# A change to a kernel

A Trainium2 kernel in Tile for eight cores. Each change is traced through the code before it is run; then its result is given, and at the end why.

## The inputs

From the reference program:

~~~python
D_MODEL = 2048
BATCH = 1
SEQ = 256
DEPTH = 1
DIFF_HEADS = 8
DIFF_HEAD_DIM = 64
DIFF_V_DIM = 2 * DIFF_HEAD_DIM
DIFF_WIDTH = DIFF_HEADS * DIFF_V_DIM
SWA_Q_HEADS = 16
SWA_KV_HEADS = 4
SWA_GROUP = SWA_Q_HEADS // SWA_KV_HEADS
SWA_HEAD_DIM = 64
SWA_WIDTH = SWA_Q_HEADS * SWA_HEAD_DIM
SWA_KV_WIDTH = SWA_KV_HEADS * SWA_HEAD_DIM
WINDOW = 128
Q_BLOCK = 128
D_FF = 5504
NORM_EPS = 1e-6
N_BRANCHES = 2
NEG_INF = -1e30
COL_SIZES = (DIFF_WIDTH, DIFF_WIDTH, DIFF_WIDTH, SWA_WIDTH, SWA_KV_WIDTH, SWA_KV_WIDTH, N_BRANCHES * D_MODEL)
IN_COLS = DIFF_WIDTH * 3 + SWA_WIDTH + 2 * SWA_KV_WIDTH + N_BRANCHES * D_MODEL
kernel_name = "hybrid_diffattn_swa_sink_gated_macaron"
_drawn_inputs = setup_float32
def setup_float32(seed: int = 0) -> dict:
    key = jax.random.key(0)
    ks = jax.random.split(key, 20)
    f32 = jnp.float32
    def w(k, shape, fan_in):
        return jax.random.normal(k, shape, f32) * (fan_in ** -0.5)
    def gain(k, dim):
        return 1.0 + 0.02 * jax.random.normal(k, (DEPTH, dim), f32)
    return {
        "x": jax.random.normal(ks[0], (BATCH, SEQ, D_MODEL), f32),
        "ffn1_norm_pre": gain(ks[1], D_MODEL),
        "ffn1_w_in": w(ks[2], (DEPTH, D_MODEL, 2 * D_FF), D_MODEL),
        "ffn1_w_out": w(ks[3], (DEPTH, D_FF, D_MODEL), D_FF),
        "ffn1_norm_post": gain(ks[4], D_MODEL),
        "mix_norm_pre": gain(ks[5], D_MODEL),
        "w_in": w(ks[6], (DEPTH, D_MODEL, IN_COLS), D_MODEL),
        "diff_lambda": 0.1 * jax.random.normal(ks[7], (DEPTH, 4, DIFF_HEAD_DIM), f32),
        "diff_subln": gain(ks[8], DIFF_V_DIM),
        "swa_sinks": 0.5 * jax.random.normal(ks[9], (DEPTH, SWA_Q_HEADS), f32),
        "w_branch_diff": w(ks[10], (DEPTH, DIFF_WIDTH, D_MODEL), DIFF_WIDTH),
        "w_branch_swa": w(ks[11], (DEPTH, SWA_WIDTH, D_MODEL), SWA_WIDTH),
        "w_out": w(ks[12], (DEPTH, D_MODEL, D_MODEL), D_MODEL),
        "mix_norm_post": gain(ks[13], D_MODEL),
        "ffn2_norm_pre": gain(ks[14], D_MODEL),
        "ffn2_w_in": w(ks[15], (DEPTH, D_MODEL, 2 * D_FF), D_MODEL),
        "ffn2_w_out": w(ks[16], (DEPTH, D_FF, D_MODEL), D_FF),
        "ffn2_norm_post": gain(ks[17], D_MODEL),
    }
def setup_float32(seed=0):
    import zlib
    import numpy as np
    out = dict(_drawn_inputs(seed))
    spreads = {}
    factors = {'ffn1_norm_pre': 3.036,
     'ffn1_norm_post': 4.606,
     'diff_subln': 11.218,
     'swa_sinks': 17.708,
     'mix_norm_post': 10.917,
     'ffn2_norm_pre': 18.579,
     'ffn2_norm_post': 117.278}
    for name, (base, spread) in spreads.items():
        noise = np.random.default_rng([zlib.crc32(name.encode()), seed]).standard_normal(out[name].shape)
        drawn = base * np.exp(spread * noise) if base else spread * noise
        out[name] = __import__('jax').numpy.asarray(drawn.astype(out[name].dtype))
    for name, factor in factors.items():
        out[name] = (out[name] * factor).astype(out[name].dtype)
    return out
def setup_inputs():
    return {k: jnp.asarray(v).astype(jnp.bfloat16) for k, v in setup_float32(0).items()}
~~~

## The kernel

This version passes the check below. Parts that the changes do not touch are left out, as marked.

~~~python
import math
import numpy as np
import concourse.bass as bass
from concourse import mybir
BF = mybir.dt.bfloat16
F32 = mybir.dt.float32
ACT = mybir.ActivationFunctionType
OP = mybir.AluOpType
AX = mybir.AxisListType
ET = mybir.EngineType
P = 128
NKT = 16
def pos(k):
    return (k % 2) * 8 + k // 2
DFF = 688
NJ = 6
EPS = 1e-6
ALL8 = ("core_a", "core_b", "hbm")
def input_shard_spec():
    return {
        "ffn1_w_out": (None, ALL8, None),
        "ffn2_w_out": (None, ALL8, None),
        "w_branch_diff": (None, None, ALL8),
        "w_branch_swa": (None, None, ALL8),
        "w_out": (None, ALL8, None),
        "swa_sinks": (None, ALL8),
    }
# ... lines 28 to 53 left out
def _own_sel():
    import ml_dtypes
    c = np.zeros((8, P, 16), np.float32)
    for r in range(8):
        for t in range(16):
            c[r, 16 * r + t, t] = 1.0
    return c.reshape(8 * P, 16).astype(ml_dtypes.bfloat16)
def kernel(tc, ins, outs):
    nc = tc.nc
    pid = nc.partition_id()
# ... lines 64 to 74 left out
    ):
        def pa(dtype=F32):
            return ps.tile([P, 512 if dtype == F32 else 1024], dtype, tag="a", bufs=6, name="pa")
        def po(dtype=F32):
            return ps.tile([P, 512 if dtype == F32 else 1024], dtype, tag="o", bufs=2, name="po")
        loads = []
        def ld(out, in_, depth=None):
            d = nc.sync.dma_start(out=out, in_=in_)
            if depth is not None and len(loads) >= depth:
                tc.add_manual_dep(d.ins, loads[-depth].ins.name,
                                  mybir.DependencyInfo(mybir.DependencyClass.Sync, mybir.DependencyReason.DATA),
                                  reason="bounded load queue")
            loads.append(d)
        cbf = per.tile([P, 1296], BF, name="cbf")
        graw = per.tile([80, 128], BF, name="graw")
        xr = [per.tile([P, 2048], BF, name=f"xr{h}") for h in range(2)]
        W1 = [per.tile([P, 2, 640], BF, name=f"w1_{k}") for k in range(NKT)]
        WR = per.tile([P, NKT, 2, 64], BF, name="wr")
        W2 = [per.tile([P, 2048], BF, name=f"w2_{j}") for j in range(NJ)]
        bias = per.tile([P, 3, 256], F32, name="bias")
        own = per.tile([P, 16], BF, name="own")
        subln = per.tile([P, 128], BF, name="subln")
        lamr = per.tile([P, 256], BF, name="lamr")
        snk = per.tile([P, 2], BF, name="snk")
        WM = [per.tile([P, 4, 1152], BF, name=f"wm{g}") for g in range(4)]
        WO = per.tile([P, 2, 2048], BF, name="wo")
        gains = per.tile([P, 96], F32, name="gains")
        gperm = per.tile([P, 96], F32, name="gperm")
        gpp = per.tile([P, 2, 16], F32, name="gpp")
        gfin = per.tile([P, 256], BF, name="gfin")
        XT = [per.tile([P, NKT, P], BF, name=f"xt{h}") for h in range(2)]
        RB = [per.tile([P, P], F32, name=f"rb{h}") for h in range(2)]
        RR0 = [per.tile([P, 1], F32, name=f"rr{h}") for h in range(2)]
        XRES = [per.tile([P, NKT, 16], F32, name=f"xres{h}") for h in range(2)]
        identf = per.tile([P, P], F32, name="identf")
        onesf = per.tile([P, P], F32, name="onesf")
        modf = per.tile([P, P], F32, name="modf")
        cst = per.tile([P, 4], F32, name="cst")
        KT = per.tile([P, 2, 2, P], BF, name="kt_all")
        QZ = [per.tile([P, 4, P], BF, name=f"qz{h}") for h in range(2)]
        VV = per.tile([P, 2, 192], BF, name="vv")
        GT = [per.tile([P, 4, P], F32, name=f"gt{h}") for h in range(2)]
        RCV = [per.tile([P, 2048], BF, name=f"rcv{h}") for h in range(2)]
        HB = [per.tile([P, 2048], BF, name=f"hb{h}") for h in range(2)]
        OBT = [per.tile([P, 2048], BF, name=f"ob{h}") for h in range(2)]
        RBX = [[per.tile([P, P], F32, name=f"rbx{s}{h}") for h in range(2)] for s in range(2)]
        OB = [t[:].rearrange("p (r f) -> p r f", r=8) for t in OBT]
        FB = HB
        YP = xr
        WB = [XT[i][:].rearrange("p k t -> p (k t)").rearrange("p (r c) -> p r c", r=8) for i in range(2)]
        ident, ones, sel = cbf[:, 0:128], cbf[:, 128:256], cbf[:, 256:272]
        selc = cbf[:, 272:1296].rearrange("p (c m) -> p c m", c=8)
        wz = per.tile([P, 512], BF, name="wz")
        nc.vector.memset(wz[:], 0.0)
        def warm(n):
            o = po()
            for _ in range(n):
                nc.tensor.matmul(o[:], wz[:, 0:P], wz[:], start=True, stop=True)
        nc.scalar.dma_start(out=graw[0:16, :], in_=ins["ffn1_norm_pre"][0, :].rearrange("(k d) -> k d", k=16))
        ld(cbf[:, 0:272], cbf_d[:, 0:272])
        for q in range(2):
            ld(xr[0][:, q * 1024:(q + 1) * 1024], x[0, 0:128, q * 1024:(q + 1) * 1024])
        for i, n in enumerate(["ffn1_norm_post", "mix_norm_pre", "mix_norm_post", "ffn2_norm_pre"]):
            nc.scalar.dma_start(out=graw[16 * i + 16:16 * i + 32, :], in_=ins[n][0, :].rearrange("(k d) -> k d", k=16))
        nc.scalar.preload_act_table_set("natural_log_exp_and_others")
        nc.gpsimd.memset(WR[:, :, :, 48:64], 0.0)
        for h in range(2):
            nc.gpsimd.memset(QZ[h][:].rearrange("p a t -> p (a t)"), 0.0)
        def load_w1(name, depth, mid=None):
            src = ins[name][0].rearrange("k (g c) -> k g c", g=2)
            rs = ins[name][0].rearrange("(k p) (g c) -> p k g c", p=P, g=2)
            for k in range(NKT):
                if depth is None:
                    ld(W1[k][:], src[k * P:(k + 1) * P, :, bass.ds(pid * DFF, 640)])
                else:
                    for g in range(2):
                        ld(W1[k][:, g, :], src[k * P:(k + 1) * P, g, bass.ds(pid * DFF, 640)], depth)
                if mid and k in mid:
                    mid[k]()
                if k in (10, 12):
                    g = (k - 10) // 2
                    ld(WR[:, :, g, 0:48], rs[:, :, g, bass.ds(pid * DFF + 640, 48)], depth)
        def load_w2(name, depth):
            w = 1024 if depth is None else 512
            for q in range(2048 // w):
                for j in range(NJ):
                    n = min(P, DFF - j * P)
                    cs = slice(q * w, q * w + w)
                    ld(W2[j][:n, cs], ins[name][0, j * P:j * P + n, cs], depth)
        def load_x1():
            ld(xr[1][:], x[0, 128:256, :])
            ld(own[:], own_d[bass.ds(pid * P, P), :])
        load_w1("ffn1_w_in", None, {1: load_x1})
        load_w2("ffn1_w_out", None)
        ld(lamr[:], ins["diff_lambda"].rearrange("o a d -> o (a d)").broadcast_to([P, 256]))
        ld(snk[:], ins["swa_sinks"][0:1, :].broadcast_to([P, 2]))
        ld(subln[:], ins["diff_subln"][0:1, :].broadcast_to([P, 128]))
        wi = ins["w_in"][0]
        half = pid // 2
        D, DG, DB = 4, 3, 4
        def load_qkv():
            for g in range(4):
                rows = wi[g * 512:(g + 1) * 512, :].rearrange("(k p) c -> p k c", p=P)
                for k in range(4):
                    ld(WM[g][:, k, 0:512].rearrange("p (s c) -> p s c", s=4),
                       rows[:, k, 0:4096].rearrange("p (s c) -> p s c", s=4)[:, :, bass.ds(pid * 128, 128)], D)
                for s in range(2):
                    ld(WM[g][:, :, 512 + 64 * s:576 + 64 * s], rows[:, :, bass.ds(half * 64 + (4096 + 256 * s), 64)], D)
        def load_gates():
            for g in range(4):
                rows = wi[g * 512:(g + 1) * 512, :].rearrange("(k p) c -> p k c", p=P)
                for s in range(2):
                    ld(WM[g][:, :, 640 + 256 * s:896 + 256 * s],
                       rows[:, :, bass.ds(pid * 256 + (4608 + 2048 * s), 256)], DG)
        def load_small():
            ld(bias[:].rearrange("p a b -> p (a b)"), bias_d[bass.ds(pid * P, P), :], D)
        def load_branch():
            for i, n in enumerate(["w_branch_diff", "w_branch_swa"]):
                for q in range(4):
                    ld(WB[i][:, 2 * q:2 * q + 2, :], ins[n][0, 256 * q:256 * q + 256, :].rearrange("(k p) c -> p k c", p=P), DB)
            for q in range(4):
                for j in range(2):
                    ld(WO[:, j, q * 512:(q + 1) * 512], ins["w_out"][0, j * P:(j + 1) * P, q * 512:(q + 1) * 512], DB)
        def load_late_small():
            ld(cbf[:, 272:1296], cbf_d[:, 272:1296], D)
            for c in range(8):
                ld(gfin[16 * c:16 * c + 16, :], ins["ffn2_norm_post"][0:1, 256 * c:256 * c + 256].broadcast_to([16, 256]), D)
# ... lines 202 to 204 left out
        GN = {n: i for i, n in enumerate(["pre1", "post1", "prem", "postm", "pre2"])}
        G1 = gains[:, 0:16]
        def gq(n):
            return gperm[:, 16 * GN[n]:16 * GN[n] + 16]
        for i, v in enumerate([EPS, math.log(0.5), math.log(0.8)]):
            nc.vector.memset(cst[:, i:i + 1], v)
        LB = {1.0: 0.0, 0.5: cst[:, 1:2], 0.8: cst[:, 2:3]}
        def rpow(dst, src, n, post):
            nc.scalar.activation(dst, src, ACT.Ln, bias=cst[:, 0:1], scale=1.0 / n)
            nc.scalar.activation(dst, dst, ACT.Exp, bias=LB[post], scale=-0.5)
        def sigm(dst, src):
            nc.vector.tensor_scalar(src, src, -43.0, None, OP.max)
            nc.scalar.activation(dst, src, ACT.Exp, scale=-1.0)
            nc.scalar.activation(dst, dst, ACT.Ln, bias=1.0)
            nc.scalar.activation(dst, dst, ACT.Exp, scale=-1.0)
# ... lines 220 to 223 left out
        def gains_rest():
            gp = po(BF)
            nc.tensor.transpose(gp[:, 0:80], graw[:], ident[0:80, 0:80])
            nc.vector.tensor_copy(gains[:, 16:80], gp[:, 16:80])
            nc.vector.tensor_copy(gperm[:, 0:80].rearrange("p (n j c) -> p n j c", n=5, j=2), gains[:, 0:80].rearrange("p (n c j) -> p n j c", n=5, j=2))
            nc.vector.tensor_tensor(gpp[:, 0, :], gq("post1"), gq("prem"), OP.mult)
            nc.vector.tensor_tensor(gpp[:, 1, :], gq("postm"), gq("pre2"), OP.mult)
# ... lines 231 to 241 left out
        def stage0_ss(h):
            ss = wk.tile([P, 1], F32, name="ss0")
            nc.scalar.activation(WO[:, h, :], xr[h][:], ACT.Square, accum_out=ss[:])
            rpow(RR0[h][:], ss[:], 2048, 1.0)
            return ss
        def stage0_s(h):
            dg = wk.tile([P, P], F32, bufs=1, name="dg")
            nc.vector.tensor_scalar(dg[:], identf[:], RR0[h][:], None, OP.mult)
            rp = po()
            nc.tensor.matmul(rp[:, 0:128], onesf[:], dg[:], start=True, stop=True)
            nc.scalar.copy(RB[h][:], rp[:, 0:128])
            op_ = po()
            for k in range(NKT):
                nc.tensor.matmul(op_[:, pos(k) * 16:(pos(k) + 1) * 16], xr[h][:, k * P:(k + 1) * P], own[:], start=True, stop=True)
            nc.scalar.copy(XRES[h][:].rearrange("p k t -> p (k t)"), op_[:, 0:256])
        class FfnIn:
            def __init__(self, xsrc):
                self.x = xsrc
                self.b = [pa() for _ in range(3)]
            def k(self, k):
                for t in range(10):
                    nc.tensor.matmul(
                        self.b[t // 4][:, (t % 4) * P:(t % 4 + 1) * P], W1[k][:, t % 2, (t // 2) * P:(t // 2 + 1) * P], self.x(k),
                        start=(k == 0 and t % 4 == 0), stop=(k == NKT - 1), skip_group_check=True)
            def rem(self):
                for k in range(NKT):
                    nc.tensor.matmul(self.b[2][:, 2 * P:3 * P], WR[:, k].rearrange("p g c -> p (g c)"), self.x(k),
                                     start=False, stop=(k == NKT - 1), skip_group_check=True)
            def silu(self, rb):
                hT = wk.tile([P, NJ, P], BF, tag="hT", name="hT")
                parts = []
                for b in range(2):
                    v = self.b[b][:].rearrange("p (j g t) -> p j g t", j=2, g=2)
                    parts.append((v[:, :, 0, :], v[:, :, 1, :], hT[:, 2 * b:2 * b + 2, :], P, 2))
                v = self.b[2][:].rearrange("p (j t) -> p j t", j=4)
                parts.append((v[:, 0:1, :], v[:, 1:2, :], hT[:, 4:5, :], P, 1))
                parts.append((v[0:48, 2:3, :], v[64:112, 2:3, :], hT[0:48, 5:6, :], 48, 1))
                self.hT = hT
                def fin(i, g1, th):
                    gg, uu, hh, n, c = parts[i]
                    nc.vector.tensor_tensor(th[:n], th[:n], g1[:n], OP.mult)
                    nc.vector.tensor_tensor(hh, uu, th[:n], OP.mult)
                prev = None
                for i, (gg, uu, hh, n, c) in enumerate(parts):
                    g1 = wk.tile([P, c, P], F32, tag=f"g1{i}", bufs=1, name="g1")
                    th = wk.tile([P, c, P], F32, tag=f"th{i}", bufs=1, name="th")
                    nc.vector.tensor_tensor(g1[:n], gg, rb[:n, :].unsqueeze(1).broadcast_to([n, c, P]), OP.mult)
                    sigm(th[:n], g1[:n])
                    if prev:
                        fin(*prev)
                    prev = (i, g1, th)
                    yield
                fin(*prev)
                yield
        with tc.collective(replica_groups=G8, shared_outs=[t[:] for t in [*RCV, *HB, *OBT, *RBX[0], *RBX[1]]], sems=26) as cc:
            sems = list(cc.sems)
            def send(dst, src, **kw):
                s = sems.pop(0)
                inc = cc.remote_dma_broadcast_einops(dst, src, remote_sem=s, **kw)
                cc.wait_inc(s, inc, acquire=[dst])
            def project(h, lhs, rhs, nk, rr, alloc):
                yp = YP[h]
                sc = rr if rr is not None else 1.0
                for c in range(8):
                    cs = slice(c * 256, c * 256 + 256)
                    o = alloc()
                    for j in range(nk):
                        nc.tensor.matmul(o[:, 0:256], lhs(j), rhs(j)[:, cs], start=(j == 0), stop=(j == nk - 1))
                        if j < nk - 1:
                            yield
                    if c % 2 == 0:
                        nc.vector.tensor_scalar(yp[:, cs], o[:, 0:256], sc, None, OP.mult)
                    else:
                        nc.scalar.mul(yp[:, cs], o[:, 0:256], sc)
                    if c in (3, 7):
                        hs = slice((c - 3) * 256, (c + 1) * 256)
                        send(RCV[h][:, hs], yp[:, hs], rearrange="R (S p) f -> S (R p) f")
                    yield
            def ffn_out(h, hT, rr):
                def kk(j):
                    return min(P, DFF - j * P)
                return project(h, lambda j: hT[:kk(j), j, :], lambda j: W2[j][:kk(j), :], NJ, rr, pa)
            def colsum(src):
                sq = wk.tile([P, 256], BF, tag="sq", name="sq")
                nc.scalar.activation(sq[:], src, ACT.Square)
                return sq
            def colsum_mm(sq):
                sp = pa()
                for k in range(NKT):
                    nc.tensor.matmul(sp[:, 0:16], ones, sq[:, k * 16:(k + 1) * 16], start=(k == 0), stop=(k == NKT - 1))
                return sp
            def b16(v):
                return v.unsqueeze(1).broadcast_to([P, NKT, 16])
            def bk(v):
                return v.unsqueeze(2).broadcast_to([P, NKT, 16])
            RRX = {}
            def chain(s, h, post, pre, scale):
                rcv = RCV[h]
                xgp = wk.tile([P, NKT, 16], F32, tag="xgp", name="xgp")
                nc.gpsimd.tensor_tensor(xgp[:], XRES[h][:], bk(gq(pre)), OP.mult)
                yield
                yt = pa()
                for k in range(NKT):
                    nc.tensor.matmul(yt[:, pos(k) * 16:(pos(k) + 1) * 16], rcv[:, k * P:(k + 1) * P], sel, start=True, stop=True)
                y3 = yt[:, 0:256].rearrange("p (k t) -> p k t", k=NKT)
                sq = colsum(yt[:, 0:256])
                yg = wk.tile([P, NKT, 16], F32, tag="yg", bufs=1, name="yg")
                nc.vector.tensor_tensor(yg[:], y3, bk(gpp[:, s, :]), OP.mult)
                yx = wk.tile([P, NKT, 16], F32, tag="yx", bufs=1, name="yx")
                nc.vector.tensor_tensor(yx[:], y3, bk(gq(post)), OP.mult)
                yield
                sp = colsum_mm(sq)
                r = wk.tile([P, 16], F32, tag="r", name="r")
                rpow(r[:], sp[:, 0:16], 2048, scale)
                nc.vector.tensor_tensor(yg[:], yg[:], b16(r[:]), OP.mult)
                hn = wk.tile([P, NKT, 16], BF, tag="hn", name="hn")
                nc.vector.tensor_tensor(hn[:], yg[:], xgp[:], OP.add)
                send(HB[h][:].rearrange("p (r f) -> p r f", r=8), hn[:].rearrange("p k t -> p (k t)"), repeat="R p f -> S p R f")
                nc.vector.tensor_tensor(yx[:], yx[:], b16(r[:]), OP.mult)
                nc.vector.tensor_tensor(XRES[h][:], yx[:], XRES[h][:], OP.add)
                sq2 = colsum(XRES[h][:].rearrange("p k t -> p (k t)"))
                yield
                sp2 = colsum_mm(sq2)
                r2 = wk.tile([P, 16], F32, tag="r2", name="r2")
                rpow(r2[:], sp2[:, 0:16], 2048, 1.0)
                send(RBX[s][h][:].rearrange("p (r f) -> p r f", r=8), r2[:], repeat="R p f -> S p R f")
                yield
                rp = pa()
                nc.tensor.matmul(rp[:, 0:1], RBX[s][h][0:1, :], onesf[0:1, 0:1], start=True, stop=True)
                rr = wk.tile([P, 2], F32, tag=f"rrx{s}", name="rr")
                nc.scalar.copy(rr[:, 0:1], rp[:, 0:1])
                nc.scalar.mul(rr[:, 1:2], rp[:, 0:1], 0.125)
                RRX[s, h] = rr
                yield
            def final_res(h):
                xt = pa()
                for j in range(2):
                    nc.tensor.transpose(xt[:, j * P:(j + 1) * P], XRES[h][:, j * 8:(j + 1) * 8, :].rearrange("p k t -> p (k t)"), identf[:])
                xf = wk.tile([P, NKT, 16], F32, tag="xgp", name="xf")
                nc.scalar.copy(xf[:].rearrange("p k t -> p (k t)"), xt[:, 0:256])
                return xf
            def final_norm(h, xf):
                rcv = RCV[h]
                yt = pa()
                for c in range(8):
                    nc.tensor.matmul(yt[:, 0:256], selc[:, c, :], rcv[:, c * 256:(c + 1) * 256], start=(c == 0), stop=(c == 7))
                jq = wk.tile([P, 256], BF, tag="sq", name="jq")
                sf = wk.tile([P, 1], F32, tag="sf", name="sf")
                nc.scalar.activation(jq[:], yt[:, 0:256], ACT.Square, accum_out=sf[:])
                yg = wk.tile([P, 256], F32, tag="yg", bufs=1, name="ygf")
                nc.vector.tensor_tensor(yg[:], yt[:, 0:256], gfin[:], OP.mult)
                yield
                sp = pa()
                nc.tensor.matmul(sp[:, 0:1], modf[:], sf[:], start=True, stop=True)
                r = wk.tile([P, 1], F32, tag="rf", name="rf")
                rpow(r[:], sp[:, 0:1], 2048, 0.5)
                xff = xf[:].rearrange("p k t -> p (k t)")
                fb3 = FB[h][:].rearrange("p (q c f) -> p q c f", q=2, c=8)
                od3 = out[0, h * P:(h + 1) * P, :].rearrange("t (c q f) -> t q c f", c=8, q=2)
                for q in range(2):
                    fs = slice(q * 128, q * 128 + 128)
                    xo = wk.tile([P, 128], BF, tag=f"xo{q}", name="xo")
                    nc.vector.scalar_tensor_tensor(xo[:], yg[:, fs], r[:], xff[:, fs], OP.mult, OP.add)
                    send(FB[h][:, q * 1024:(q + 1) * 1024], xo[:], repeat="R (c t) f -> S (R t) (c f)", sizes={"c": 8})
                    nc.sync.dma_start(out=od3[:, q], in_=fb3[:, q])
                yield
            def hsrc(h):
                return lambda k: HB[h][:].rearrange("p (r f) -> p r f", r=8)[:, :, pos(k) * 16:(pos(k) + 1) * 16]
            def wm(k):
                return WM[k // 4][:, k % 4, :]
            def mix_unit(o, col, h):
                hs = hsrc(h)
                for k in range(NKT):
                    nc.tensor.matmul(o, wm(k)[:, col:col + P], hs(k), start=(k == 0), stop=(k == NKT - 1))
                    if k == 7:
                        yield
            QV = {}
            def qkv(h):
                for br, (ck, cq) in enumerate(((128, 0), (512, 384))):
                    qk = pa()
                    QV[h, br] = qk
                    yield from mix_unit(qk[:, 0:P], ck, h)
                    yield
                    yield from mix_unit(qk[:, P:2 * P], cq, h)
                    nc.scalar.copy(QZ[h][0:64, 2 * br, :], qk[0:64, P:2 * P])
                    nc.scalar.copy(QZ[h][64:128, 2 * br + 1, :], qk[64:128, P:2 * P])
                    if br == 1:
                        vt = wk.tile([P, 2, P], BF, tag="vt", name="vt")
                        QV[h, 3] = vt
                        nc.scalar.copy(vt[64:128, 1, :], qk[64:128, 0:P])
                    yield
                v = pa()
                yield from mix_unit(v[:, 0:P], 256, h)
                nc.scalar.copy(vt[:, 0, :], v[:, 0:128])
                yield
            def k_evac(h, br):
                qk = QV[h, br]
                rb = RBX[0][h]
                if br == 0:
                    nc.vector.tensor_tensor(KT[:, 0, h, :], qk[:, 0:P], rb[:], OP.mult)
                else:
                    nc.vector.tensor_tensor(KT[0:64, 1, h, :], qk[0:64, 0:P], rb[0:64, :], OP.mult)
                    nc.vector.tensor_tensor(KT[64:128, 1, h, :], qk[0:64, 0:P], rb[0:64, :], OP.mult)
            def v_tr(h):
                vt = QV[h, 3]
                vp = pa(BF)
                nc.tensor.transpose(vp[:, 0:P], vt[:, 0, :], ident)
                nc.tensor.transpose(vp[:, P:P + 64], vt[64:128, 1, :], ident[64:128, 64:128])
                nc.scalar.mul(VV[:, h, :], vp[:, 0:192], RRX[0, h][:, 0:1])
            GP = {}
            def gates(h):
                for q in range(2):
                    g = pa()
                    GP[h, q] = g
                    for i in range(2):
                        yield from mix_unit(g[:, i * P:(i + 1) * P], 640 + (2 * q + i) * P, h)
                        yield
            def g_evac(h, q):
                rbb = RBX[0][h][:].unsqueeze(1).broadcast_to([P, 2, P])
                gt = GT[h][:, 2 * q:2 * q + 2, :]
                nc.vector.tensor_tensor(gt, GP[h, q][:, 0:2 * P].rearrange("p (a t) -> p a t", a=2), rbb, OP.mult)
                sigm(gt, gt)
            def attention(h):
                W = P * (h + 1)
                nb = h + 1
                bs = slice(256 - W, 256)
                pp = wk.tile([P, 4, 256], BF, tag="pp", bufs=1, name="pp")
                den = wk.tile([P, 4], F32, tag="den", name="den")
                nm = wk.tile([P, 4], F32, tag="nm", name="nm")
                for br in range(2):
                    s = pa()
                    s3 = s[:, 0:2 * W].rearrange("p (c k) -> p c k", c=2)
                    kk = KT[:, br, 0:nb, :].rearrange("p b t -> p (b t)")
                    for c in range(2):
                        nc.tensor.matmul(s3[:, c, :], QZ[h][:, 2 * br + c, :], kk, start=True, stop=True)
                    sb = wk.tile([P, 2, 256], F32, tag="sb", name="sb")
# ... lines 478 to 481 left out
                    if br == 1:
                        nc.vector.tensor_tensor(nmb, nmb, nsnk[:], OP.min)
                        es = wk.tile([P, 2], F32, tag="es", name="es")
# ... lines 485 to 488 left out
                    if br == 1:
                        nc.scalar.activation(es[:], es[:], ACT.Exp)
                    yield
                tp = [None, None]
                aT = wk.tile([P, 8, P], BF, tag="aT", bufs=1, name="aT")
                n = 2 * nb * P
                for br in range(2):
                    tp = pa(BF)
                    for c in range(2):
                        for b in range(nb):
# ... lines 499 to 507 left out
                rec = wk.tile([P, 4], F32, tag="rec", name="rec")
# ... lines 509 to 515 left out
                t1 = wk.tile([P, P], F32, tag="t1", bufs=1, name="t1")
                nc.scalar.mul(t1[:], o[:, 128:256], rec[:, 1:2])
                od = wk.tile([P, P], F32, tag="od", bufs=1, name="od")
                nc.vector.scalar_tensor_tensor(od[:], o[:, 0:128], rec[:, 0:1], t1[:], OP.mult, OP.add)
                jk = wk.tile([P, P], F32, tag="jk", bufs=1, name="jk")
                so = wk.tile([P, 1], F32, tag="so", name="so")
                nc.scalar.activation(jk[:], od[:], ACT.Square, accum_out=so[:])
                ro = wk.tile([P, 1], F32, tag="ro", name="ro")
                rpow(ro[:], so[:], 128, 0.8)
                on = wk.tile([P, 256], BF, tag="on", name="on")
# ... lines 526 to 532 left out
                oT = wk.tile([P, 256], BF, tag="oT", name="oT")
# ... lines 534 to 536 left out
            def branch(h):
                b = pa()
                for br in range(2):
                    for m in range(2):
                        i = 2 * br + m
                        for r in range(8):
                            nc.tensor.matmul(b[:, i * P:(i + 1) * P], WB[br][:, r, m * P:(m + 1) * P],
                                             OB[h][:, r, br * P:(br + 1) * P], start=(r == 0), stop=(r == 7))
                zz = wk.tile([P, 2, 256], F32, tag="sb", name="zz")
                nc.vector.tensor_tensor(zz[:].rearrange("p a t -> p (a t)"), b[:], GT[h][:].rearrange("p a t -> p (a t)"), OP.mult)
                zT = wk.tile([P, 2, P], BF, tag="zT", name="zT")
                nc.vector.tensor_tensor(zT[:].rearrange("p a t -> p (a t)"), zz[:, 0, :], zz[:, 1, :], OP.add)
                return zT
            def w_out(h, zT):
                return project(h, lambda j: zT[:, j, :], lambda j: WO[:, j, :], 2, None, pa)
            def drain(g):
                for _ in g:
                    pass
            def adv(g, n=1):
                for _ in range(n):
                    next(g)
            stage0_t(0)
            nc.vector.tensor_copy(identf[:], ident)
            nc.vector.tensor_copy(onesf[:], ones)
            stage0_ss(0)
            fa = FfnIn(lambda k: XT[0][:, k, :])
            fb = FfnIn(lambda k: XT[1][:, k, :])
            for k in range(10):
                fa.k(k)
                if k == 1:
                    stage0_t(1)
# ... lines 568 to 596 left out
            lamf = per.tile([P, 2, 64], F32, name="lamf")
            lv = lamr[:].rearrange("p (a b d) -> p a b d", a=2, b=2)
            lam2 = per.tile([P, 2], F32, name="lam2")
            lame = per.tile([P, 2], F32, name="lame")
            nlam = per.tile([P, 1], F32, name="nlam")
            snkf = per.tile([P, 2], F32, name="snkf")
            nsnk = per.tile([P, 2], F32, name="nsnk")
            def small_consts():
                nc.vector.tensor_tensor(lamf[:], lv[:, :, 0, :], lv[:, :, 1, :], OP.mult)
                nc.vector.tensor_reduce(lam2[:], lamf[:], axis=AX.X, op=OP.add)
                nc.scalar.activation(lame[:], lam2[:], ACT.Exp)
                nc.vector.scalar_tensor_tensor(nlam[:], lame[:, 1:2], -0.2, lame[:, 0:1], OP.add, OP.subtract)
                nc.vector.tensor_copy(snkf[:], snk[:])
                nc.vector.tensor_scalar(nsnk[:], snk[:], -1.0, None, OP.mult)
                nc.vector.tensor_copy(modf[:].rearrange("p (c t) -> p c t", c=8), sel.unsqueeze(1).broadcast_to([P, 8, 16]))
            oB = ffn_out(1, fb.hT, RR0[1][:])
            adv(oB, 6)
            small_consts()
            adv(oB, 9)
            next(cA)
            adv(oB, 6)
            next(cA)
            adv(oB, 16)
            next(cA)
            adv(oB, 11)
            load_w2("ffn2_w_out", DB)
            cB = chain(0, 1, "post1", "prem", 0.5)
            next(cB)
            qA, qB = qkv(0), qkv(1)
            aA, aB = attention(0), attention(1)
            gA, gB = gates(0), gates(1)
            adv(qA, 2)
            adv(qA, 2)
            k_evac(0, 0)
            next(cA)
            adv(qA, 2)
            next(aA)
            next(cB)
            adv(qA, 2)
            k_evac(0, 1)
            next(cB)
            next(aA)
            adv(qA, 2)
            next(aA)
            v_tr(0)
            adv(gA, 2)
            next(cB)
            next(aA)
            adv(gA, 1)
            next(aA)
            adv(gA, 1)
            g_evac(0, 0)
            adv(gA, 2)
            next(aA)
            adv(gA, 2)
            g_evac(0, 1)
            adv(qB, 4)
            k_evac(1, 0)
            next(cB)
            adv(qB, 1)
            next(aB)
            adv(qB, 3)
            k_evac(1, 1)
            zT = branch(0)
            next(aB)
            adv(qB, 2)
            next(aB)
            oA = w_out(0, zT)
            drain(oA)
            cA = chain(1, 0, "postm", "pre2", 1.0)
            next(cA)
            v_tr(1)
            next(aB)
            adv(gB, 1)
            next(aB)
            adv(gB, 3)
            next(cA)
            adv(gB, 1)
            next(aB)
            next(cA)
            adv(gB, 3)
            g_evac(1, 0)
            next(cA)
            g_evac(1, 1)
            zT = branch(1)
            oB = w_out(1, zT)
            drain(oB)
            cB = chain(1, 1, "postm", "pre2", 1.0)
            next(cB)
            fa = FfnIn(hsrc(0))
            fa_steps = {2: cA, 4: cB, 5: cB, 8: cB, 11: cB}
            for k in range(NKT):
                fa.k(k)
                if k in fa_steps:
                    next(fa_steps[k])
            fa.rem()
            drain(fa.silu(RBX[1][0]))
            fb = FfnIn(hsrc(1))
            for k in range(NKT):
                fb.k(k)
            fb.rem()
            oA = ffn_out(0, fa.hT, RRX[1, 0][:, 0:1])
            sB = fb.silu(RBX[1][1])
            adv(sB, 2)
# ... lines 701 to 705 left out
            xf0 = final_res(0)
            xf1 = final_res(1)
            oB = ffn_out(1, fb.hT, RRX[1, 1][:, 0:1])
            nA = final_norm(0, xf0)
            adv(oB, 20)
            next(nA)
            adv(oB, 10)
            next(nA)
            drain(oB)
            drain(final_norm(1, xf1))
~~~

## The check

Each version is built for the chip and then run in the instruction-level simulator with its race detector on. The run must end, and the outputs must be finite and agree with the reference within bounds. A version can fail by a data race, a semaphore race, a deadlock, NaN or inf, wrong values, a read of memory that it has not written, or a refusal by the build. The simulator fills memory that was never written with NaN and refuses most reads of bytes that still belong to an earlier tile. Tile gives a tile its slot at its first write; tiles of one tag take their slots in the order in which the code first writes them, while other ready work may be reordered; a deadlock over slots is found when the kernel is built.

## Change 1, to the kernel above

~~~diff
--- before.py
+++ after.py
@@ -88,7 +88,7 @@
         cbf = per.tile([P, 1296], BF, name="cbf")
         graw = per.tile([80, 128], BF, name="graw")
         xr = [per.tile([P, 2048], BF, name=f"xr{h}") for h in range(2)]
-        W1 = [per.tile([P, 2, 640], BF, name=f"w1_{k}") for k in range(NKT)]
+        W1 = [per.tile([P, 2, DFF], BF, name=f"w1_{k}") for k in range(NKT)]
         WR = per.tile([P, NKT, 2, 64], BF, name="wr")
         W2 = [per.tile([P, 2048], BF, name=f"w2_{j}") for j in range(NJ)]
         bias = per.tile([P, 3, 256], F32, name="bias")
@@ -124,12 +124,12 @@
         WB = [XT[i][:].rearrange("p k t -> p (k t)").rearrange("p (r c) -> p r c", r=8) for i in range(2)]
         ident, ones, sel = cbf[:, 0:128], cbf[:, 128:256], cbf[:, 256:272]
         selc = cbf[:, 272:1296].rearrange("p (c m) -> p c m", c=8)
-        wz = per.tile([P, 512], BF, name="wz")
-        nc.vector.memset(wz[:], 0.0)
+        wz = WO[:, 0, 0:512]
+        nc.vector.memset(wz, 0.0)
         def warm(n):
             o = po()
             for _ in range(n):
-                nc.tensor.matmul(o[:], wz[:, 0:P], wz[:], start=True, stop=True)
+                nc.tensor.matmul(o[:], wz[:, 0:P], wz, start=True, stop=True)
         nc.scalar.dma_start(out=graw[0:16, :], in_=ins["ffn1_norm_pre"][0, :].rearrange("(k d) -> k d", k=16))
         ld(cbf[:, 0:272], cbf_d[:, 0:272])
         for q in range(2):
@@ -137,23 +137,25 @@
         for i, n in enumerate(["ffn1_norm_post", "mix_norm_pre", "mix_norm_post", "ffn2_norm_pre"]):
             nc.scalar.dma_start(out=graw[16 * i + 16:16 * i + 32, :], in_=ins[n][0, :].rearrange("(k d) -> k d", k=16))
         nc.scalar.preload_act_table_set("natural_log_exp_and_others")
+        HT = [per.tile([P, NJ, P], BF, name=f"ht{h}") for h in range(2)]
         nc.gpsimd.memset(WR[:, :, :, 48:64], 0.0)
+        nc.gpsimd.memset(W2[5][:, :], 0.0)
+        for h in range(2):
+            nc.gpsimd.memset(HT[h][:, 5, :], 0.0)
         for h in range(2):
             nc.gpsimd.memset(QZ[h][:].rearrange("p a t -> p (a t)"), 0.0)
         def load_w1(name, depth, mid=None):
             src = ins[name][0].rearrange("k (g c) -> k g c", g=2)
-            rs = ins[name][0].rearrange("(k p) (g c) -> p k g c", p=P, g=2)
             for k in range(NKT):
                 if depth is None:
-                    ld(W1[k][:], src[k * P:(k + 1) * P, :, bass.ds(pid * DFF, 640)])
+                    ld(W1[k][:], src[k * P:(k + 1) * P, :, bass.ds(pid * DFF, DFF)])
                 else:
                     for g in range(2):
-                        ld(W1[k][:, g, :], src[k * P:(k + 1) * P, g, bass.ds(pid * DFF, 640)], depth)
+                        ld(W1[k][:, g, :], src[k * P:(k + 1) * P, g, bass.ds(pid * DFF, DFF)], depth)
                 if mid and k in mid:
                     mid[k]()
-                if k in (10, 12):
-                    g = (k - 10) // 2
-                    ld(WR[:, :, g, 0:48], rs[:, :, g, bass.ds(pid * DFF + 640, 48)], depth)
+        def pack_rem(k):
+            nc.gpsimd.tensor_copy(WR[:, k, :, 0:48], W1[k][:, :, 640:DFF])
         def load_w2(name, depth):
             w = 1024 if depth is None else 512
             for q in range(2048 // w):
@@ -166,14 +168,15 @@
             ld(own[:], own_d[bass.ds(pid * P, P), :])
         load_w1("ffn1_w_in", None, {1: load_x1})
         load_w2("ffn1_w_out", None)
-        ld(lamr[:], ins["diff_lambda"].rearrange("o a d -> o (a d)").broadcast_to([P, 256]))
-        ld(snk[:], ins["swa_sinks"][0:1, :].broadcast_to([P, 2]))
-        ld(subln[:], ins["diff_subln"][0:1, :].broadcast_to([P, 128]))
         wi = ins["w_in"][0]
         half = pid // 2
-        D, DG, DB = 4, 3, 4
+        D, DG, DB = 4, 4, 4
         def load_qkv():
             for g in range(4):
+                if g == 2:
+                    ld(lamr[:], ins["diff_lambda"].rearrange("o a d -> o (a d)").broadcast_to([P, 256]))
+                    ld(snk[:], ins["swa_sinks"][0:1, :].broadcast_to([P, 2]))
+                    ld(subln[:], ins["diff_subln"][0:1, :].broadcast_to([P, 128]))
                 rows = wi[g * 512:(g + 1) * 512, :].rearrange("(k p) c -> p k c", p=P)
                 for k in range(4):
                     ld(WM[g][:, k, 0:512].rearrange("p (s c) -> p s c", s=4),
@@ -255,8 +258,9 @@
                 nc.tensor.matmul(op_[:, pos(k) * 16:(pos(k) + 1) * 16], xr[h][:, k * P:(k + 1) * P], own[:], start=True, stop=True)
             nc.scalar.copy(XRES[h][:].rearrange("p k t -> p (k t)"), op_[:, 0:256])
         class FfnIn:
-            def __init__(self, xsrc):
+            def __init__(self, h, xsrc):
                 self.x = xsrc
+                self.hT = HT[h]
                 self.b = [pa() for _ in range(3)]
             def k(self, k):
                 for t in range(10):
@@ -268,7 +272,7 @@
                     nc.tensor.matmul(self.b[2][:, 2 * P:3 * P], WR[:, k].rearrange("p g c -> p (g c)"), self.x(k),
                                      start=False, stop=(k == NKT - 1), skip_group_check=True)
             def silu(self, rb):
-                hT = wk.tile([P, NJ, P], BF, tag="hT", name="hT")
+                hT = self.hT
                 parts = []
                 for b in range(2):
                     v = self.b[b][:].rearrange("p (j g t) -> p j g t", j=2, g=2)
@@ -276,15 +280,19 @@
                 v = self.b[2][:].rearrange("p (j t) -> p j t", j=4)
                 parts.append((v[:, 0:1, :], v[:, 1:2, :], hT[:, 4:5, :], P, 1))
                 parts.append((v[0:48, 2:3, :], v[64:112, 2:3, :], hT[0:48, 5:6, :], 48, 1))
-                self.hT = hT
                 def fin(i, g1, th):
                     gg, uu, hh, n, c = parts[i]
                     nc.vector.tensor_tensor(th[:n], th[:n], g1[:n], OP.mult)
                     nc.vector.tensor_tensor(hh, uu, th[:n], OP.mult)
                 prev = None
+                gs = wk.tile([P, 4, P], F32, tag="k2a", bufs=1, name="gs")
+                ts = wk.tile([P, 4, P], F32, tag="k2b", bufs=1, name="ts")
                 for i, (gg, uu, hh, n, c) in enumerate(parts):
-                    g1 = wk.tile([P, c, P], F32, tag=f"g1{i}", bufs=1, name="g1")
-                    th = wk.tile([P, c, P], F32, tag=f"th{i}", bufs=1, name="th")
+                    if i < 2:
+                        g1, th = gs[:, 2 * i:2 * i + 2, :], ts[:, 2 * i:2 * i + 2, :]
+                    else:
+                        g1 = wk.tile([P, c, P], F32, tag=f"g1{i}", bufs=1, name="g1")
+                        th = wk.tile([P, c, P], F32, tag=f"th{i}", bufs=1, name="th")
                     nc.vector.tensor_tensor(g1[:n], gg, rb[:n, :].unsqueeze(1).broadcast_to([n, c, P]), OP.mult)
                     sigm(th[:n], g1[:n])
                     if prev:
@@ -318,15 +326,13 @@
                         send(RCV[h][:, hs], yp[:, hs], rearrange="R (S p) f -> S (R p) f")
                     yield
             def ffn_out(h, hT, rr):
-                def kk(j):
-                    return min(P, DFF - j * P)
-                return project(h, lambda j: hT[:kk(j), j, :], lambda j: W2[j][:kk(j), :], NJ, rr, pa)
+                return project(h, lambda j: hT[:, j, :], lambda j: W2[j][:, :], NJ, rr, pa)
             def colsum(src):
                 sq = wk.tile([P, 256], BF, tag="sq", name="sq")
                 nc.scalar.activation(sq[:], src, ACT.Square)
                 return sq
             def colsum_mm(sq):
-                sp = pa()
+                sp = po()
                 for k in range(NKT):
                     nc.tensor.matmul(sp[:, 0:16], ones, sq[:, k * 16:(k + 1) * 16], start=(k == 0), stop=(k == NKT - 1))
                 return sp
@@ -340,7 +346,7 @@
                 xgp = wk.tile([P, NKT, 16], F32, tag="xgp", name="xgp")
                 nc.gpsimd.tensor_tensor(xgp[:], XRES[h][:], bk(gq(pre)), OP.mult)
                 yield
-                yt = pa()
+                yt = po()
                 for k in range(NKT):
                     nc.tensor.matmul(yt[:, pos(k) * 16:(pos(k) + 1) * 16], rcv[:, k * P:(k + 1) * P], sel, start=True, stop=True)
                 y3 = yt[:, 0:256].rearrange("p (k t) -> p k t", k=NKT)
@@ -366,7 +372,7 @@
                 rpow(r2[:], sp2[:, 0:16], 2048, 1.0)
                 send(RBX[s][h][:].rearrange("p (r f) -> p r f", r=8), r2[:], repeat="R p f -> S p R f")
                 yield
-                rp = pa()
+                rp = po()
                 nc.tensor.matmul(rp[:, 0:1], RBX[s][h][0:1, :], onesf[0:1, 0:1], start=True, stop=True)
                 rr = wk.tile([P, 2], F32, tag=f"rrx{s}", name="rr")
                 nc.scalar.copy(rr[:, 0:1], rp[:, 0:1])
@@ -387,7 +393,7 @@
                     nc.tensor.matmul(yt[:, 0:256], selc[:, c, :], rcv[:, c * 256:(c + 1) * 256], start=(c == 0), stop=(c == 7))
                 jq = wk.tile([P, 256], BF, tag="sq", name="jq")
                 sf = wk.tile([P, 1], F32, tag="sf", name="sf")
-                nc.scalar.activation(jq[:], yt[:, 0:256], ACT.Square, accum_out=sf[:])
+                RRX["sq", h] = nc.scalar.activation(jq[:], yt[:, 0:256], ACT.Square, accum_out=sf[:])
                 yg = wk.tile([P, 256], F32, tag="yg", bufs=1, name="ygf")
                 nc.vector.tensor_tensor(yg[:], yt[:, 0:256], gfin[:], OP.mult)
                 yield
@@ -396,15 +402,20 @@
                 r = wk.tile([P, 1], F32, tag="rf", name="rf")
                 rpow(r[:], sp[:, 0:1], 2048, 0.5)
                 xff = xf[:].rearrange("p k t -> p (k t)")
-                fb3 = FB[h][:].rearrange("p (q c f) -> p q c f", q=2, c=8)
-                od3 = out[0, h * P:(h + 1) * P, :].rearrange("t (c q f) -> t q c f", c=8, q=2)
+                xo = wk.tile([P, 256], BF, tag="xo", name="xo")
+                nc.vector.scalar_tensor_tensor(xo[:], yg[:], r[:], xff, OP.mult, OP.add)
                 for q in range(2):
-                    fs = slice(q * 128, q * 128 + 128)
-                    xo = wk.tile([P, 128], BF, tag=f"xo{q}", name="xo")
-                    nc.vector.scalar_tensor_tensor(xo[:], yg[:, fs], r[:], xff[:, fs], OP.mult, OP.add)
-                    send(FB[h][:, q * 1024:(q + 1) * 1024], xo[:], repeat="R (c t) f -> S (R t) (c f)", sizes={"c": 8})
-                    nc.sync.dma_start(out=od3[:, q], in_=fb3[:, q])
-                yield
+                    send(FB[h][:, q * 1024:(q + 1) * 1024], xo[64 * q:64 * q + 64, :], repeat="R (c t) f -> S (R t) (c f)", sizes={"c": 4})
+                    if h == 1:
+                        store(1, q)
+                yield
+            def store(h, q, after=None):
+                cs = slice(q * 1024, q * 1024 + 1024)
+                d = nc.sync.dma_start(out=out[0, h * P:(h + 1) * P, cs], in_=FB[h][:, cs])
+                if after is not None:
+                    tc.add_manual_dep(d.ins, after.ins.name,
+                                      mybir.DependencyInfo(mybir.DependencyClass.Sync, mybir.DependencyReason.DATA),
+                                      reason="store behind the last exchange")
             def hsrc(h):
                 return lambda k: HB[h][:].rearrange("p (r f) -> p r f", r=8)[:, :, pos(k) * 16:(pos(k) + 1) * 16]
             def wm(k):
@@ -432,6 +443,25 @@
                     yield
                 v = pa()
                 yield from mix_unit(v[:, 0:P], 256, h)
+                nc.scalar.copy(vt[:, 0, :], v[:, 0:128])
+                yield
+            def qkv_k(h):
+                hs = hsrc(h)
+                q0, q1, v = pa(), pa(), pa()
+                QV[h, 0], QV[h, 1] = q0, q1
+                cols = [(q0, 0, 128), (q0, P, 0), (q1, 0, 512), (q1, P, 384), (v, 0, 256)]
+                for k in range(NKT):
+                    for t, o, c in cols:
+                        nc.tensor.matmul(t[:, o:o + P], wm(k)[:, c:c + P], hs(k), start=(k == 0 and o == 0), stop=(k == NKT - 1), skip_group_check=True)
+                    if k < NKT - 1:
+                        yield
+                vt = wk.tile([P, 2, P], BF, tag="vt", name="vt")
+                QV[h, 3] = vt
+                nc.scalar.copy(QZ[h][0:64, 0, :], q0[0:64, P:2 * P])
+                nc.scalar.copy(QZ[h][64:128, 1, :], q0[64:128, P:2 * P])
+                nc.scalar.copy(QZ[h][0:64, 2, :], q1[0:64, P:2 * P])
+                nc.scalar.copy(QZ[h][64:128, 3, :], q1[64:128, P:2 * P])
+                nc.scalar.copy(vt[64:128, 1, :], q1[64:128, 0:P])
                 nc.scalar.copy(vt[:, 0, :], v[:, 0:128])
                 yield
             def k_evac(h, br):
@@ -465,7 +495,7 @@
                 W = P * (h + 1)
                 nb = h + 1
                 bs = slice(256 - W, 256)
-                pp = wk.tile([P, 4, 256], BF, tag="pp", bufs=1, name="pp")
+                pp = wk.tile([P, 4, 256], BF, tag="k2a", bufs=1, name="pp")
                 den = wk.tile([P, 4], F32, tag="den", name="den")
                 nm = wk.tile([P, 4], F32, tag="nm", name="nm")
                 for br in range(2):
@@ -490,7 +520,7 @@
                         nc.scalar.activation(es[:], es[:], ACT.Exp)
                     yield
                 tp = [None, None]
-                aT = wk.tile([P, 8, P], BF, tag="aT", bufs=1, name="aT")
+                aT = wk.tile([P, 8, P], BF, tag="k2b", bufs=1, name="aT")
                 n = 2 * nb * P
                 for br in range(2):
                     tp = pa(BF)
@@ -559,8 +589,10 @@
             nc.vector.tensor_copy(identf[:], ident)
             nc.vector.tensor_copy(onesf[:], ones)
             stage0_ss(0)
-            fa = FfnIn(lambda k: XT[0][:, k, :])
-            fb = FfnIn(lambda k: XT[1][:, k, :])
+            fa = FfnIn(0, lambda k: XT[0][:, k, :])
+            fb = FfnIn(1, lambda k: XT[1][:, k, :])
+            for k in range(NKT):
+                pack_rem(k)
             for k in range(10):
                 fa.k(k)
                 if k == 1:
@@ -610,89 +642,94 @@
                 nc.vector.tensor_scalar(nsnk[:], snk[:], -1.0, None, OP.mult)
                 nc.vector.tensor_copy(modf[:].rearrange("p (c t) -> p c t", c=8), sel.unsqueeze(1).broadcast_to([P, 8, 16]))
             oB = ffn_out(1, fb.hT, RR0[1][:])
+            adv(oB, 17)
+            next(cA)
             adv(oB, 6)
-            small_consts()
-            adv(oB, 9)
-            next(cA)
-            adv(oB, 6)
-            next(cA)
-            adv(oB, 16)
-            next(cA)
-            adv(oB, 11)
+            next(cA)
+            adv(oB, 12)
+            next(cA)
+            adv(oB, 13)
             load_w2("ffn2_w_out", DB)
             cB = chain(0, 1, "post1", "prem", 0.5)
             next(cB)
-            qA, qB = qkv(0), qkv(1)
+            qA, qB = qkv_k(0), qkv(1)
             aA, aB = attention(0), attention(1)
             gA, gB = gates(0), gates(1)
-            adv(qA, 2)
-            adv(qA, 2)
+            adv(qA, 8)
+            next(cA)
+            adv(qA, 4)
+            next(cB)
+            adv(qA, 3)
+            next(cB)
+            adv(qA, 1)
+            small_consts()
             k_evac(0, 0)
-            next(cA)
-            adv(qA, 2)
+            next(aA)
+            k_evac(0, 1)
             next(aA)
             next(cB)
-            adv(qA, 2)
-            k_evac(0, 1)
-            next(cB)
-            next(aA)
-            adv(qA, 2)
+            adv(qB, 2)
             next(aA)
             v_tr(0)
-            adv(gA, 2)
-            next(cB)
+            adv(qB, 2)
             next(aA)
-            adv(gA, 1)
-            next(aA)
-            adv(gA, 1)
-            g_evac(0, 0)
-            adv(gA, 2)
-            next(aA)
-            adv(gA, 2)
-            g_evac(0, 1)
-            adv(qB, 4)
             k_evac(1, 0)
             next(cB)
             adv(qB, 1)
+            next(aA)
+            adv(qB, 1)
+            adv(qB, 2)
+            k_evac(1, 1)
+            next(aA)
             next(aB)
-            adv(qB, 3)
-            k_evac(1, 1)
+            adv(qB, 2)
+            next(aB)
+            adv(gA, 4)
+            g_evac(0, 0)
+            next(aB)
+            v_tr(1)
+            adv(gA, 4)
+            g_evac(0, 1)
             zT = branch(0)
             next(aB)
-            adv(qB, 2)
+            adv(gB, 1)
             next(aB)
             oA = w_out(0, zT)
             drain(oA)
             cA = chain(1, 0, "postm", "pre2", 1.0)
             next(cA)
-            v_tr(1)
+            adv(gB, 2)
             next(aB)
             adv(gB, 1)
-            next(aB)
-            adv(gB, 3)
             next(cA)
             adv(gB, 1)
-            next(aB)
-            next(cA)
-            adv(gB, 3)
             g_evac(1, 0)
             next(cA)
+            adv(gB, 2)
+            next(cA)
+            adv(gB, 1)
             g_evac(1, 1)
             zT = branch(1)
             oB = w_out(1, zT)
             drain(oB)
             cB = chain(1, 1, "postm", "pre2", 1.0)
             next(cB)
-            fa = FfnIn(hsrc(0))
-            fa_steps = {2: cA, 4: cB, 5: cB, 8: cB, 11: cB}
+            fa = FfnIn(0, hsrc(0))
+            fb = FfnIn(1, hsrc(1))
+            for k in range(NKT):
+                pack_rem(k)
+            fa_steps = {2: cA, 5: cB, 6: cB, 8: cB, 10: cB}
+            nb = 0
             for k in range(NKT):
                 fa.k(k)
                 if k in fa_steps:
                     next(fa_steps[k])
+                if k >= 11:
+                    fb.k(nb)
+                    nb += 1
             fa.rem()
             drain(fa.silu(RBX[1][0]))
-            fb = FfnIn(hsrc(1))
-            for k in range(NKT):
+            for k in range(nb, NKT):
                 fb.k(k)
             fb.rem()
             oA = ffn_out(0, fa.hT, RRX[1, 0][:, 0:1])
@@ -707,9 +744,13 @@
             xf1 = final_res(1)
             oB = ffn_out(1, fb.hT, RRX[1, 1][:, 0:1])
             nA = final_norm(0, xf0)
+            nB = final_norm(1, xf1)
             adv(oB, 20)
             next(nA)
             adv(oB, 10)
             next(nA)
             drain(oB)
-            drain(final_norm(1, xf1))
+            next(nB)
+            store(0, 0, RRX["sq", 1])
+            store(0, 1, RRX["sq", 1])
+            next(nB)
~~~

### Trace

1. Hunks in order.
 - `W1[k]` grows from 640 to `DFF`=688 columns. `wz` becomes `WO[:, 0, 0:512]`.
 - `HT[0..1]` replace tag `hT`. Pool memsets are added on `W2[5]` and `HT[h][:, 5, :]`.
 - The strided loads of `WR` become `pack_rem` copies on Pool.
 - The `lamr`, `snk` and `subln` loads move into `load_qkv` at `g == 2`. `DG` goes from 3 to 4.
 - Silu scratch `gs`, `ts` shares tags `k2a`, `k2b` (bufs=1) with `pp` and `aT`.
 - `ffn_out` contracts all 128 rows for j=5. Chain PSUM tiles move from tag `a` (6) to `o` (2).
 - The final exchange is split by partition half. `store` is added, with a manual dependency for h=0.
 - `qkv_k` is added. The driver sequence is reordered, and the second `fb.k` is interleaved with `fa.k`.

2. `wz`: who writes those bytes before `warm`? `nc.vector.memset(wz, 0.0)` does, and it is the first write to `WO`. Later `stage0_ss(0)` puts squares there and `load_branch` puts weights. `warm` reads finite bytes into a `po` tile that `warm` itself never reads. The order comes from Tile's tracking on `WO`, so the alias costs only waiting.

3. Space per partition. `W1` adds 16·2·48·2 = 3072 bytes and `wz` frees 1024. Four scratch tiles of 1024 (`g10`, `g11`, `th0`, `th1`) plus `pp` and `aT` (2048 each) become two tags of 2048, which frees 4096. `HT` adds 3072, while the old `hT` tag frees at least 1536. Two `xo` tags of 256 bytes become one of 512. The worst case is 3072−1024−4096+3072−1536 = −512, so no growth.

4. `W1` and `WR`. For pid=7, columns 4816 to 5504 end exactly at c=5504. `pack_rem(k)` copies two runs of 48, from 640:688 into 0:48, SBUF to SBUF, which Pool may do. `WR[:, :, :, 48:64]` keeps its memset zeros. Is the second `pack_rem` reading new weights? The call to `load_w1` for ffn2 is in the left-out lines. The printed `fa.k(k)` needs the same tiles loaded by that place, and the pack sits directly in front of it. The WAR between the first `rem` and the second pack is on tile `WR`, hence tracked.

5. Could Pool waiting in `pack_rem(15)` block something its load needs? The first-pass loads have no dependency on Pool copies. In the second pass a load waits for first-pass readers and earlier loads, all earlier in the code. No printed edge runs from a later Pool item back to such a load.

6. j=5 rows. `W2[5][:, :]` and `HT[h][:, 5, :]` are zeroed whole. Both `load_w2` calls write `W2[j][:n]` with n=688−640=48, and silu writes `hT[0:48, 5:6, :]`. Rows 48 to 127 are therefore 0·0 in every FFN, with no NaN.

7. `gs`, `ts` with bufs=1: can one silu start before the other frees them? In the second FFN, `drain(fa.silu(...))` ends before `sB` begins. `pp` and `aT` of `aA` come after the first FFN. All six `next(aA)` precede the first `next(aB)`, and all six of `aB` precede the second silu. The first FFN's silu interleaving lies in left-out lines 568 to 596 and cannot be checked. The old tags `g10` and `th0` were also single-slot per part.

8. Chain on tag `o`. Each `yt` is read by `colsum`, `yg` and `yx` in its own step. Could `yg` (bufs=1) hold a `yt` forever? The second-round order is `cA` steps 1 to 4, step 5 at k=2, then `cB` steps 2 to 5 at k=5, 6, 8, 10. In the first round, `cA` takes steps before `cB`'s second: three inside `oB` (17+6+12+13=48=8·6), the last after `adv(qA, 8)`. Each `yg` is consumed by `hn` before the next is written, so two slots suffice.

9. `qkv_k`. It yields 15 times in the loop and once at the end; 8+4+3+1=16. At k=0, `(q0, 0, 128)` has start true and clears the bank's bits. `(q0, P, 0)` has start false and finds its columns clear, so it overwrites, the idiom that the Trainium skill's PSUM page describes for two groups in one bank. Only the first matmul of each of `q0`, `q1`, `v` clears. At k=7 both halves accumulate. At k=15 the copies follow, and `vt[64:128, 1, :]` is exactly what `v_tr` reads.

10. Generator counts. `qB`: 2+2+1+1+2+2=10, matching 4+4+2. `k_evac(1, 0)` comes at 4 and `k_evac(1, 1)` at 8, both with their units complete. `gA`: 4 then 8. `gB`: 1+2+1+1=5 at `g_evac(1, 0)`, which needs 4; then 8 at `g_evac(1, 1)`. `v_tr(0)` falls between the third and fourth `next(aA)` as before; `v_tr(1)` falls between the third and fourth of `aB`. `RRX[0, h]` and `RBX[0][h]` are set earlier in both cases. `small_consts` precedes the first `next(aA)`, so `nsnk` is ready for br=1; `load_qkv`, called in unseen lines, must precede `qA`.

11. Slots of `a` in the second FFN. `fa` takes three, `fb` takes three from k=11, total 6. The chain steps meanwhile draw on `o`. `oA`'s first tile waits for `fa`'s banks, freed by the drained silu, which needs no `a` tile. `fb.k` runs with nb 0 to 4 at k=11 to 15, then 5 to 15; all sixteen, once each. `HB[1]` was sent at k=6, before them.

12. Remote overwrites. `HB[h]` is resent in `chain(1, h)`, after every core's `w_out(h)`. That needs `branch(h)`, hence `GT[h]`, hence its gate matmuls, and attention for qkv. `gA` finishes before `branch(0)` and `gB` before `branch(1)`. So a peer cannot overwrite `HB[h]` while it is still being read. The final write to `HB[h]` follows every core's `ffn_out(h)`, after the `fa`/`fb` reads.

13. Semaphores: 6·2 from `project`, 4·2 from `chain`, 4 from the finals, and the rest in attention's unseen lines. No printed send was added or removed, so `sems=26` keeps its balance.

14. Final exchange. `xo` row 16c+t holds columns 256c+f. The half from 64q gives c=4q+c', landing at q·1024+256c'+f, which is the column range `store` writes. Rows R·16+t are tokens. `xf` agrees: transpose j, row c is k=2c+j. `store(0, q, RRX["sq", 1])` is issued after `next(nB)` set that key. The edge points backwards, so it makes no cycle; `FB[0]` arrived through `acquire=[dst]`.

15. Forecast. No fault was met in the printed lines. The riskiest new access is the full-height read of `hT[:, 5, :]` and `W2[5]`, closed by `nc.gpsimd.memset(W2[5][:, :], 0.0)` and the `HT` memset. The shared `k2a`/`k2b` tags in the unseen first silu remain as residual doubt about a deadlock. The version should pass.

Verdict before the run: it passes the check (chance of passing: 82 in 100).

### Result

The version passed the check.

## Why change 1 passed

A near version read memory that it had not written, or went out of bounds:

~~~text
concourse.bass_interp.WorkerFailure: Worker process crashed during simulation: 1 (exit code 1), 2 (exit code 1), 3 (exit code 1), 4 (exit code 1), 5 (exit code 1), 6 (exit code 1), 7 (exit code 1), 8 (exit code 1)
Worker 1 raised RuntimeError: Attempt to read data for sbuf tensor nsnk_962 (id: 99) accessed memory that's uninitialized
(The other workers' errors are in this exception's `raised`, and on stderr.)
~~~

From that version to this one:

~~~diff
--- before.py
+++ after.py
@@ -174,4 +174,8 @@
         def load_qkv():
             for g in range(4):
+                if g == 2:
+                    ld(lamr[:], ins["diff_lambda"].rearrange("o a d -> o (a d)").broadcast_to([P, 256]))
+                    ld(snk[:], ins["swa_sinks"][0:1, :].broadcast_to([P, 2]))
+                    ld(subln[:], ins["diff_subln"][0:1, :].broadcast_to([P, 128]))
                 rows = wi[g * 512:(g + 1) * 512, :].rearrange("(k p) c -> p k c", p=P)
                 for k in range(4):
@@ -188,7 +192,4 @@
         def load_small():
             ld(bias[:].rearrange("p a b -> p (a b)"), bias_d[bass.ds(pid * P, P), :], D)
-            ld(lamr[:], ins["diff_lambda"].rearrange("o a d -> o (a d)").broadcast_to([P, 256]))
-            ld(snk[:], ins["swa_sinks"][0:1, :].broadcast_to([P, 2]))
-            ld(subln[:], ins["diff_subln"][0:1, :].broadcast_to([P, 128]))
         def load_branch():
             for i, n in enumerate(["w_branch_diff", "w_branch_swa"]):
@@ -662,4 +663,5 @@
             next(cB)
             adv(qA, 1)
+            small_consts()
             k_evac(0, 0)
             next(aA)
@@ -667,5 +669,4 @@
             next(aA)
             next(cB)
-            small_consts()
             adv(qB, 2)
             next(aA)
~~~

The most fragile point is where `small_consts()` stands. It is the only printed writer of `nsnk`: `nc.vector.tensor_scalar(nsnk[:], snk[:], -1.0, None, OP.mult)`.

The reader is in `attention`, under `br == 1`: `nc.vector.tensor_tensor(nmb, nmb, nsnk[:], OP.min)`. In the printed lines each pass of the `br` loop ends in its only `yield`, so the first `next(aA)` traces `br` 0 and the second traces `br` 1.

The passing version calls `small_consts()` after `adv(qA, 1)`, before `k_evac(0, 0)` and the first `next(aA)`. The write is traced ahead of the read, and Tile orders the pair.

The near version called it after the second `next(aA)` and a `next(cB)`. There the read was traced first, with no earlier write to depend on; the later write could only be ordered behind it. Its message names this tensor: `sbuf tensor nsnk_962` `accessed memory that's uninitialized`. The message does not name the reading instruction; the `OP.min` line is the only printed reader of `nsnk`. The other two hunks move the loads of `lamr`, `snk` and `subln`; none of them writes `nsnk`, so those hunks do not make this fault.

The deciding rule is that dependencies follow the order in which the code traces accesses. It comes from Tile's access history; the refusal of unwritten bytes is in the check and the message. The kernel before the change was protected by the call after `adv(oB, 6)`, ahead of any `next(aA)`. No chip run of either version is shown.

The trace in hindsight. The forecast was right. Step 10 decided it: "`small_consts` precedes the first `next(aA)`, so `nsnk` is ready for br=1". That is exactly what the near version broke.

Recounted: 16 advances of `qA`, 10 of `qB`, 8 each of `gA` and `gB`, 48 of `oB`, and 12+8+4=24 sends from `project`, `chain` and `final_norm` against 26 semaphores. Four of the 24 come from the first `ffn_out(0)` and the first `cA`, whose calls are in left-out lines.

Step 15 named the full-height `hT` and `W2[5]` reads as riskiest. They are closed as stated, but the near run points to the `nsnk` read.

Steps 4, 7, 8, 10 and 13 rested partly on left-out lines: the second weight load, the first silu's interleaving, the start of the first `cA`, the loading call before `qA`, and attention's sends together with the calls of the first `ffn_out(0)` and the first `cA`. The pass settles step 7's doubt about a build deadlock over `k2a` and `k2b`.

To carry over. When a driver of generators is reordered and a block of constant setup moves, find which `next()` traces the first read of each constant and check that the call that writes it stands earlier in the code.
